# A change to a kernel

A Trainium2 kernel in raw Bass. Each change is traced through the code before it is run; then its result is given, and at the end why.

## The inputs

From the reference program:

~~~python
D_MODEL = 1024
BATCH = 1
SEQ = 256
DEPTH = 2
NORM_EPS = 1e-6
D_FF = 256 * ((8 * D_MODEL // 3 + 255) // 256)
CHUNK = 64
MIX_W = D_MODEL
M_DH = 64
M_W = MIX_W // 4
M_HEADS = M_W // M_DH
R_DH = 64
R_W = MIX_W // 4
R_HEADS = R_W // R_DH
ROPE_BASE = 10000.0
G_DH = 128
G_W = MIX_W - M_W - R_W
G_HEADS = G_W // G_DH
CONV_K = 4
IN_SIZES = (M_W, M_W, M_W, M_W, M_HEADS, M_HEADS,
            R_W, R_W, R_W, R_W,
            G_W, G_W, G_W, G_W, G_HEADS, G_HEADS)
IN_W = sum(IN_SIZES)
D_MIX = D_MODEL
GLA_HEADS = 4
GLA_WIDTH = D_MIX // 2
GLA_DV = GLA_WIDTH // GLA_HEADS
GLA_DK = GLA_DV // 2
GLA_GATE_RANK = 16
GLA_GATE_NORMALIZER = 16.0
SGU_WIDTH = D_MIX - GLA_WIDTH
SGU_GROUPS = 4
SGU_GROUP_DIM = SGU_WIDTH // SGU_GROUPS
SGU_WINDOW = 128
COL_Q = GLA_HEADS * GLA_DK
COL_K = GLA_HEADS * GLA_DK
COL_V = GLA_WIDTH
COL_R = GLA_WIDTH
COL_A = GLA_GATE_RANK
COL_SU = SGU_WIDTH
COL_SV = SGU_WIDTH
PEER_HEADS = 8
PEER_NKEYS = 128
PEER_TOPK = 16
PEER_DQ = 256
def setup_inputs(seed=0):
    out = dict(first_inputs(seed))
    for name, value in second_inputs(seed + 1).items():
        if name != "x":
            out[name + "_2"] = value
    return out
def setup_inputs(seed=0):
    import zlib
    import numpy as np
    out = dict(_drawn_inputs(seed))
    spreads = {}
    factors = {'m_i_bias': 64.0,
     'm_out_norm': 4.452,
     'r_out_norm': 4.469,
     'g_out_norm': 3.413,
     'ffn2_norm': 3.595,
     'b_gate_2': 4.482,
     'gla_norm_g_2': 7.229,
     'sgu_ln_g_2': 7.656,
     'sgu_ln_b_2': 18.335,
     'sgu_b_2': 17.37}
    for name, (base, spread) in spreads.items():
        noise = np.random.default_rng([zlib.crc32(name.encode()), seed]).standard_normal(out[name].shape)
        drawn = base * np.exp(spread * noise) if base else spread * noise
        out[name] = __import__('jax').numpy.asarray(drawn.astype(out[name].dtype))
    for name, factor in factors.items():
        out[name] = (out[name] * factor).astype(out[name].dtype)
    return out
~~~

## The kernel

This version passes the check below. Parts that the changes do not touch are left out, as marked.

~~~python
from contextlib import ExitStack
import numpy as np
import concourse.bass as bass
from concourse import mybir
F32 = mybir.dt.float32
U32 = mybir.dt.uint32
F32R = mybir.dt.float32r
F16 = mybir.dt.float16
ALU = mybir.AluOpType
ACT = mybir.ActivationFunctionType
AX_X = mybir.AxisListType.X
P = 128
D = 1024
T = 256
NB = T // P
DC = D // P
DEPTH = 2
D_FF = 2816
FT = D_FF // P
# ... lines 20 to 22 left out
NKEYS = 128
# ... lines 24 to 30 left out
LEVELS = 7
# ... lines 32 to 40 left out
C_ID, C_TRI, C_ONE, C_IOTA = 0, 128, 256, 384
C_N = C_IOTA + 128
C_RET, C_COS, C_SIN, C_N1 = 0, 1024, 1088, 1152
# ... lines 44 to 77 left out
    for part, stages in parts:
# ... lines 79 to 85 left out
def build_program(nc, x, stream, consts, consts1, levels, p1, p2, swt, wa, wgu, rows1, rows2, rows3, out):
    ctx = ExitStack()
    with ctx:
        def sem(name):
            return ctx.enter_context(nc.semaphore(name))
# ... lines 91 to 101 left out
        xcs = at("xsp", place, [P, DC, 2, T], F32R)
        xsp = xcs.rearrange("p c s t -> p s c t")
# ... lines 104 to 110 left out
        acts = at("acts", place + 8192 + 4 * 1536, [P, 4, P])
# ... lines 112 to 116 left out
        hsp = at("hsp", place, [P, 2, 2, T], F32R)
# ... lines 118 to 128 left out
        st = at("st", place, [P, 32])
# ... lines 130 to 138 left out
        ACC = [ctx.enter_context(nc.psum_tensor(f"acc{i}", [P, 512], F32)) for i in range(4)]
        ident = cst[:, C_ID:C_ID + 128]
# ... lines 141 to 158 left out
        masks = area(LEVELS, P)
        def lvl(n):
            return masks[:, n, :]
# ... lines 162 to 164 left out
        cst1 = area(C_N1)
# ... lines 166 to 169 left out
        tok = area(NB, 1792)
# ... lines 171 to 195 left out
        rope = area(NB, 512)
        ropt = area(4, 512)
# ... lines 198 to 203 left out
        NT = area(4, NB, P)
        XI = area(8, P)
# ... lines 206 to 219 left out
        TI = over(xs[:, 0:1, :], "p (a t) -> p a t", a=8, t=P)
        WI = over(xs[:, 1:2, :], "p (a t) -> p a t", a=8, t=P)
# ... lines 222 to 227 stand in the diff
        swt_sb = area(4, P)
        wa_sb = area(DC, 16)
# ... lines 230 to 254 left out
        job_done = sem("job_done")
        tok_taken = sem("tok_taken")
# ... lines 257 to 290 left out
        act_low = sem("act_low")
        xsp_high = sem("xsp_high")
        rows_free = sem("rows_free")
        side_free = sem("side_free")
        named = {}
        def ev(name):
            if name not in named:
                named[name] = sem(name)
            return named[name]
        def halves(a, n):
            if len(a.shape) == 3:
                a = a.rearrange("p m t -> p (m t)")
            return a.rearrange("p (k r s) -> p k r s", r=2, s=1 << n)
        class Group:
            def __init__(self, part, name):
                self.k, self.j, self.u = BASE[part, name]
            def bank(self, q):
                return W[(self.k + q) % 4]
            def claim(self, pe, q, it=0):
                n = (self.k + q) // 4
                if n > 0:
                    pe.wait_ge(bank_free[(self.k + q) % 4], n + it)
            def ready(self, eng, q):
                eng.wait_ge(job_done, self.j + q + 1)
            def ready_unit(self, eng, i, it=0):
                eng.wait_ge(unit_done, self.u + i + 1 + it)
            def free(self, ins, q):
                ins.then_inc(bank_free[(self.k + q) % 4], 1)
            def freed(self, eng, q, it=0):
                eng.wait_ge(bank_free[(self.k + q) % 4], (self.k + q) // 4 + 1 + it)
            def unit(self, pe, i, it=0):
                n = self.u + i
                pe.wait_ge(low_done, n + 1 + it)
                return wsp[:, n % SPLIT, :, :]
        class Pairs(Group):
            def bank(self, c):
                return W[(self.k + c // 2) % 4][:, T * (c % 2):T * (c % 2) + T]
            def both(self, c):
                return W[(self.k + c // 2) % 4][:, :]
            def free(self, ins, c, n=1):
                ins.then_inc(bank_free[(self.k + c // 2) % 4], n)
            def freed(self, eng, c):
                eng.wait_ge(bank_free[(self.k + c // 2) % 4], (self.k + c // 2) // 4 + 1 + c % 2)
# ... lines 334 to 342 left out
        class Splitter:
            def __init__(self, eng, high):
                self.eng, self.high, self.next = eng, high, 0
            def one(self, n, it=0, body=6):
                src, dst = ring[:, n % RING, :], wsp[:, n % SPLIT, :, :]
                if self.high:
# ... lines 349 to 351 left out
                    self.eng.activation(dst[:, 0, :], src, ACT.Copy).then_inc(high_done, 1)
# ... lines 353 to 356 left out
            def upto(self, n):
                while self.next <= min(n, UNITS - 1):
                    self.one(self.next)
                    self.next += 1
        TILES = 2 * DEPTH * FT
# ... lines 362 to 375 left out
        def _(sp):
# ... lines 377 to 395 left out
            def act_out(U, l, j, q, it=0):
# ... lines 397 to 400 left out
                else:
                    sp.dma_start(second_rows[l][j][:, P:T], acts[:, j % 4, :]).then_inc(acts_slot[j % 4], 16)
            def second_back(l, j, it=0):
                if j >= 4:
                    sp.wait_ge(gated, NKEYS * l + j - 3 + it * UNITS_BODY)
# ... lines 406 to 454 left out
        def serve(pool, a, times=1):
            for _ in range(times):
                served[0] += 1
                pool.wait_ge(ev("square_ready"), served[0])
                pool.tensor_tensor(a, a, mhalf.broadcast_to(a.shape), ALU.pow).then_inc(ev("rsqrt_ready"), 1)
        def pool_mix1(pool, step, part, l):
            serve(pool, st[:, 2:3])
            serve(pool, st[:, 3:4])
            pool.wait_ge(ev("mrow_ready"), l + 1)
            pool.dma_start(row_dram[l], mrow[0:4, :]).then_inc(rows_out, 16)
            serve(pool, kn)
# ... lines 466 to 482 stand in the diff
                    .then_inc(zeroed, 16)
            pool.wait_ge(ev("conv_silu"), 3 * l + 3)
# ... lines 485 to 487 left out
            for _ in range(2):
# ... lines 489 to 491 left out
        def _(pool):
# ... lines 493 to 499 left out
            for l in range(DEPTH):
                serve(pool, st[:, 2:3])
                serve(pool, st[:, 3:4])
                if l == 0:
                    pool.dma_start(masks, levels[LEVELS:2 * LEVELS].rearrange("n p t -> p n t")).then_inc(const_in, 16)
                    pool.dma_start(cst1, consts1).then_inc(const_in, 16)
                    pool.dma_start(pr2[:, :, :], p2.rearrange("l p n -> p l n")).then_inc(const_in, 16)
                    pool.wait_ge(const_in, 48)
                    load_rows(rows2[0, 0], rows2[0, 1])
# ... lines 509 to 514 stand in the diff
            serve(pool, st[:, 3:4])
# ... lines 516 to 523 stand in the diff
                pool.wait_ge(rows_free, 3 * l + 1)
                load_rows(rows3[l, 0], rows3[l, 1])
                pool.wait_ge(ev("bc_ready"), l + 1)
                for m in range(LEVELS + 1):
                    s = 1 << m
                    if m >= 2:
                        pool.wait_ge(ev("lv_exp"), (LEVELS + 1) * l + m - 1)
# ... lines 531 to 548 left out
                with pool.Fori(0, POOL_LOWS // RING) as it:
                    for n in range(first, first + RING):
                        pool.wait_ge(high_done, n + 1 + RING * it)
                        dst = wsp[:, n % SPLIT, :, :]
                        pool.tensor_tensor(dst[:, 1, :], ring[:, n % RING, :], dst[:, 0, :].bitcast(F32), ALU.subtract)                            .then_inc(low_done, 1)
# ... lines 554 to 563 left out
                pool.wait_ge(scattered, ROUND * PH * (l + 1))
                pool.wait_ge(g_done, GROUPS * (l + 1))
                pool.dma_start(h, saved).then_inc(h_back, 16)
# ... lines 567 to 572 stand in the diff
        def _(pe):
            PARTS = ((0, 0), (0, 1), (1, 0))
            def busy_bank(G, q, n):
                G.claim(pe, q)
                for _ in range(n):
                    pe.matmul(G.bank(q)[:, :], lhsT=xsp[:, 0, 6, 0:128],
# ... lines 579 to 598 left out
            def norm_xT(part, src, first, second, busy, between=None):
# ... lines 600 to 611 left out
                if between is not None:
                    acc_claim(pe, between)
                    for _ in range(5):
                        pe.matmul(ACC[0][:, :], lhsT=xsp[:, 0, 6, 0:128],
                                  rhs=xcs[:, 4, :, :].rearrange("p s t -> p (s t)"), start=True, stop=True)
                for c in range(DC):
                    if c == 0:
                        pe.wait_ge(ev(second[0]), second[1])
                    elif c == DC // 2:
# ... lines 621 to 626 stand in the diff
                busy_bank(G, 3, busy)
                for q in range(n):
# ... lines 629 to 634 left out
                    mm.then_inc(job_done, 1)
                return G
            def down_unit(G, i, act, first, last, it=0):
                w = G.unit(pe, i, it)
                for b in range(NB):
                    order = [(m, n) for n in range(2) for m in range(3)] if last else [(m, n) for m in range(3) for n in range(2)]
                    for m, n in order:
                        pa, pw = PARTS[m]
                        mm = pe.matmul(ACC[2 * b + n][:, :], lhsT=act[:, pa, 128 * b:128 * b + 128],
                                       rhs=w[:, pw, 512 * n:512 * n + 512],
                                       start=(first and m == 0), stop=(last and m == 2))
                        if last and m == 2 and n == 0:
                            mm.then_inc(ev("half_block"), 1)
# ... lines 648 to 657 stand in the diff
                            mm = pe.matmul(ACC[2 * b + n][:, :], lhsT=acts[u][:, pa, 128 * b:128 * b + 128],
                                           rhs=ws[u][:, pw, 512 * n:512 * n + 512], start=False, stop=(u == 1 and m == 2))
                            if u and m == 2 and n == 0:
                                mm.then_inc(ev("half_block"), 1)
                        if b:
                            mm.then_inc(unit_done, 1)
                        elif u:
                            mm.then_inc(ev("first_block"), 1)
            def ffn(part, n, tiles):
# ... lines 667 to 673 left out
                def down(t, first, last, it=0):
                    pe.wait_ge(act_low, tiles + t + 1 + 2 * it)
# ... lines 676 to 689 left out
            def mix1(part, l):
# ... lines 691 to 698 left out
                def tokens(t):
# ... lines 700 to 702 left out
                    elif i == 0 and g >= 2:
                        pe.wait_ge(tok_taken, 8 * l + 2 * (g - 1))
# ... lines 705 to 721 left out
                mm.then_inc(job_done, 1)
# ... lines 723 to 729 left out
                mm.then_inc(job_done, 1)
# ... lines 731 to 739 left out
                pe.matmul(o[:, 20:24], lhsT=ones, rhs=cg[:, 1, 4:8], start=True, stop=True).then_inc(job_done, 1)
# ... lines 741 to 746 left out
                mm.then_inc(job_done, 1)
                def head_sums(name, sq_):
# ... lines 749 to 754 left out
                    mm.then_inc(job_done, 1)
# ... lines 756 to 758 left out
                def spread(name, src, first, n):
                    G = Group(part, name)
                    for q in range(2):
# ... lines 762 to 767 left out
                        mm.then_inc(job_done, 1)
# ... lines 769 to 776 left out
                mm.then_inc(job_done, 1)
# ... lines 778 to 782 left out
                mm.then_inc(job_done, 1)
                def pair_products(name, first):
                    G = Group(part, name)
                    for q in range(2):
# ... lines 787 to 793 left out
                        mm.then_inc(job_done, 1)
# ... lines 795 to 800 left out
                bb, inv0 = Group(part, "bb"), Group(part, "inv0")
                n8 = NT.rearrange("p h b t -> p (h b) t")
                for half in range(2):
                    bb.freed(pe, half)
                    inv0.claim(pe, half)
                    for m in range(4):
                        mm = pe.transpose(inv0.bank(half)[:, 128 * m:128 * m + 128], n8[:, 4 * half + m, :], ident)
                    mm.then_inc(job_done, 1)
                tokens(0)
# ... lines 810 to 846 stand in the diff
                        i = 2 * n + q
                        G.claim(pe, q)
                        for b in range(NB):
                            t = slice(128 * b, 128 * b + 128)
                            pe.transpose(G.bank(q)[:, 128 * b:128 * b + 128], cT[:, 4 + i, t], ident)
                            mm = pe.transpose(G.bank(q)[:, 256 + 128 * b:384 + 128 * b], cT[:, 8 + i, t], ident)
                        mm.then_inc(job_done, 1)
                def head_scores(name, qk, q0, k0, pair):
# ... lines 855 to 857 left out
                    for b in range(NB):
                        for i in (2 * pair, 2 * pair + 1):
# ... lines 860 to 863 left out
                            else:
                                pe.matmul(G.bank(i)[:, 256:384], lhsT=kh[:, 128:256], rhs=qh[:, 128:256],
                                          start=True, stop=True).then_inc(job_done, 1)
                def head_out(name, p, v, n, of):
                    G, scores = Group(part, name), Group(part, of)
                    for b in range(NB):
# ... lines 870 to 877 left out
                        mm.then_inc(job_done, 1)
# ... lines 879 to 911 left out
                pe.wait_ge(ev("rope_ready"), l + 1)
                for q in range(4):
# ... lines 914 to 918 left out
                    mm.then_inc(job_done, 1)
                pe.wait_ge(tok_taken, 8 * l + 4)
# ... lines 921 to 932 left out
                def heads(name, pairs):
# ... lines 934 to 939 left out
                    mm.then_inc(job_done, 1)
# ... lines 941 to 946 left out
                pe.wait_ge(tok_taken, 8 * l + 6)
# ... lines 948 to 963 left out
                pe.wait_ge(tok_taken, 8 * (l + 1))
                G = Group(part, "wout0")
                for c in range(4):
                    Y0.freed(pe, c)
                    down_unit(G, c, xsp[:, :, c, :], c == 0, False)
                Y1 = make_xT(part, y, "yT1", ("y_ready", l + 1), 4, 4)
                G = Group(part, "wout1")
# ... lines 971 to 979 stand in the diff
                G.claim(pe, 0)
                pe.wait_ge(ev("wa_low"), l + 1)
                for c in range(DC):
                    X.freed(pe, c)
                    for m, (px, pw) in enumerate(PARTS):
                        mm = pe.matmul(G.bank(0)[0:16, 0:T], lhsT=w16[:, pw, 16 * c:16 * c + 16], rhs=xsp[:, px, c, :],
                                       start=(c == 0 and m == 0), stop=(c == DC - 1 and m == 2))
                mm.then_inc(job_done, 1)
                S, G, QK4 = G, Group(part, "logg"), Group(part, "tt")
                for q in range(4):
                    QK4.claim(pe, q)
                    product_unit(QK4, q, QK4.bank(q)[:, 0:T])
                    if q == 0:
# ... lines 993 to 998 left out
                        mm.then_inc(job_done, 1)
                K = Group(part, "tok")
                taken = 8 * (DEPTH + l)
                def tokens(t):
# ... lines 1003 to 1005 left out
                    elif i == 0 and g >= 2:
                        pe.wait_ge(tok_taken, taken + 2 * (g - 1))
# ... lines 1008 to 1016 left out
                def diagonal():
# ... lines 1018 to 1022 left out
                    for m in range(2):
                        for b in range(NB):
                            for odd in range(2):
# ... lines 1026 to 1029 left out
                                if m and b:
                                    mm.then_inc(job_done, 1)
                def level_products(n):
                    G = Group(part, f"lvl{n}")
                    pe.wait_ge(ev("lv_ready"), (LEVELS + 1) * l + n + 1)
                    G.claim(pe, 0)
                    G.claim(pe, 1)
                    for m in range(2):
                        for b in range(NB if n < LEVELS else 1):
                            for odd in range(2):
# ... lines 1040 to 1047 left out
                                if m and (b or n == LEVELS):
                                    mm.then_inc(job_done, 1)
# ... lines 1050 to 1058 left out
                pe.wait_ge(tok_taken, taken + 2)
                L.freed(pe, 0)
                L.freed(pe, 1)
                for b in range(NB):
# ... lines 1063 to 1069 left out
                    mm.then_inc(job_done, 1)
# ... lines 1071 to 1076 left out
                for b in range(NB):
# ... lines 1078 to 1081 left out
                    mm.then_inc(job_done, 1)
                pe.wait_ge(tok_taken, taken + 8)
                G = Group(part, "wout")
                for c in range(4):
                    Y0.freed(pe, c)
                    down_unit(G, c, ysp[:, :, c, :], c == 0, False)
                Y1 = make_xT(part, y, "yT1", ("y_ready", DEPTH + l + 1), 4, 4)
# ... lines 1089 to 1097 stand in the diff
                for q in range(16):
                    G.claim(pe, q)
# ... lines 1100 to 1103 left out
                for b in range(NB):
                    for i in range(PH):
# ... lines 1106 to 1114 left out
                        if b and i % 2:
                            mm.then_inc(job_done, 1)
# ... lines 1117 to 1129 left out
                mm.then_inc(job_done, 1)
# ... lines 1131 to 1148 left out
                def value_unit(i, first, last, it=None):
                    n = 0 if it is None else it
                    pe.wait_ge(act_low, n * 6 + (TILES + NKEYS * l + i + 1))
                    down_unit(G, i, hsp[:, i % 2, :, :], first, last, 6 * n)
                value_unit(0, True, False)
                value_unit(1, False, False)
                with pe.Fori(0, 20) as it:
                    for q in range(6):
# ... lines 1157 to 1164 stand in the diff
                mix1(f"mix1{l}", l)
                ffn(f"ffn2{l}", 3 * l + 3, (2 * l + 1) * FT)
            for l in range(DEPTH):
# ... lines 1168 to 1170 left out
        def _(act):
            step = Chain(act, act_step)
            split = Splitter(act, True)
            def xsp_highs(part, name, gain, first=0, n=DC, dst=xsp):
                G = Group(part, name)
                for q in range(n):
                    c = first + q
                    G.ready(act, q)
                    act.activation(dst[:, 0, c, :], G.bank(q)[:, 0:T], ACT.Copy,
                                   scale=1.0 if gain is None else gain[:, c:c + 1]).then_inc(xsp_high, 1)
            def x_highs(part, gain):
                G = Pairs(part, "xT")
                for c in range(0, DC, 2):
                    G.ready(act, c + 1)
                    if gain is not None:
                        for d in (c, c + 1):
                            act.activation(xsp[:, 0, d, :], G.bank(d), ACT.Copy, scale=gain[:, d:d + 1]).then_inc(xsp_high, 1)
# ... lines 1188 to 1198 left out
            def squares(before=None, ahead=None):
                for b in range(NB):
                    if b and ahead is not None:
                        split.upto(ahead)
                    for n in range(2):
# ... lines 1204 to 1212 left out
                        act.activation(xs[:, b, s], h[:, b, s], ACT.Square, scale=1.0 / 32,
                                       accum_out=st[:, 8 + 2 * b + n:9 + 2 * b + n]).then_inc(ev("sumsq_half"), 1)
# ... lines 1215 to 1223 left out
            def ffn(part, l, gain, before, tiles):
# ... lines 1225 to 1236 left out
                def high(t, it=0):
# ... lines 1238 to 1240 left out
                    act.activation(hsp[:, t % 2, 0, :], prod[:, t % 2, :], ACT.Copy).then_inc(act_high, 1)
# ... lines 1242 to 1259 left out
            def mix1(part, l):
                act.wait_ge(const_in, 48)
                act.activation(w16[:, 0, :], pr1[:, l, P_W16:P_W16 + 128], ACT.Copy).then_inc(ev("w16_high"), 1)
# ... lines 1263 to 1327 left out
                K = Group(part, "tok")
                def turned(n):
# ... lines 1330 to 1337 stand in the diff
                        o = ACC[2 * (g % 2) + b]
                        if g == 0:
                            ins = act.activation(tok[:, b, 256:768], o[:, :], ACT.Copy)
                        elif g == 1:
                            act.activation(vaug[:, b, :, 0:64], o[:, 0:256].rearrange("p (h d) -> p h d", h=4), ACT.Copy)
                            ins = act.activation(tok[:, b, 0:256], o[:, 256:512], ACT.Sigmoid)
# ... lines 1344 to 1348 left out
                        ins.then_inc(tok_taken, 1)
                def keys_values(n):
# ... lines 1351 to 1354 left out
                    for q in range(2):
                        i = 2 * n + q
                        G.ready(act, q)
                        act.activation(kd[:, i, :], G.bank(q)[:, 0:128], ACT.Copy, scale=kel[:, i:i + 1])
                        for b in range(NB):
                            act.activation(kbe[:, i, b, :], G.bank(q)[:, 128 * b:128 * b + 128], ACT.Copy,
                                           scale=kfac[:, b, i:i + 1])
# ... lines 1362 to 1370 stand in the diff
                       .then_inc(ev("ew_ready"), 1)
# ... lines 1372 to 1384 stand in the diff
                turned(4)
                split.upto(K.u + 12)
                G = Group(part, "rtr")
                for q in range(4):
                    G.ready(act, q)
# ... lines 1390 to 1425 left out
            def mix2(part, l):
                act.wait_ge(ev("wa_in"), 16 * (l + 1))
                act.activation(w16[:, 0, :], wa_sb.rearrange("p c n -> p (c n)"), ACT.Copy).then_inc(ev("wa_high"), 1)
# ... lines 1429 to 1444 left out
                def decays(m):
                    act.wait_ge(ev("diff_ready"), (LEVELS + 1) * l + m + 1)
                    if m >= 2:
                        act.wait_ge(ev("lv_ready"), (LEVELS + 1) * l + m - 1)
                    act.activation(lv_e[:, m % 2], dff[:, m % 2], ACT.Exp, scale=1.0 / 16.0).then_inc(ev("lv_exp"), 1)
                def taken(g):
                    func, at = ((ACT.Copy, 0), (ACT.Silu, 512), (ACT.Gelu, 1536), (ACT.Gelu, 1024))[g]
                    K.ready_unit(act, 4 * g + 3)
                    for b in range(NB):
                        act.activation(tok2[:, b, at:at + 512], ACC[2 * (g % 2) + b][:, :], func).then_inc(tok_taken, 1)
# ... lines 1455 to 1474 left out
            def peer(part, l):
# ... lines 1476 to 1511 left out
                def stage(j, it=0):
                    act.wait_ge(gated, it * 6 + (NKEYS * l + j + 1))
# ... lines 1514 to 1556 left out
        def _(dve):
# ... lines 1558 to 1640 left out
            def ffn(part, l, gain, tiles):
# ... lines 1642 to 1649 left out
                def up(t, it=0):
# ... lines 1651 to 1655 left out
                    if tiles + t >= 2:
                        dve.wait_ge(act_low, tiles + t - 1 + 2 * it)
                    tt(prod[:, t % 2, :], usum, sil[:, t % 2, :], ALU.mult).then_inc(prod_done, 1)
                def low(t, it=0):
                    dve.wait_ge(prod_done, tiles + t + 1 + 2 * it)
                    dve.wait_ge(act_high, tiles + t + 1 + 2 * it)
                    tt(hsp[:, t % 2, 1, :], prod[:, t % 2, :], hsp[:, t % 2, 0, :].bitcast(F32), ALU.subtract)\
                        .then_inc(act_low, 1)
# ... lines 1664 to 1705 left out
            def mix1(part, l):
# ... lines 1707 to 1745 left out
                tt(el, gl, cs[:, :, 4:8], ALU.subtract).then_inc(ev("gcols_ready"), 1)
# ... lines 1747 to 1815 left out
                K = Group(part, "tok")
                def halves(name):
                    G = Group(part, name)
                    for half in range(2):
# ... lines 1820 to 1837 stand in the diff
                split.upto(K.u + 4)
                subtract(1)
                dve.wait_ge(bm_in, 16 * (l + 1))
                for a in range(4):
                    ins = ts(ew[:, a, 256:384], ew[:, a, 128:256], pk[:, 1, a:a + 1], 0.0, ALU.subtract, ALU.max)
# ... lines 1843 to 1852 left out
                tri4 = tri.unsqueeze(1).broadcast_to([P, 4, P])
                tt(ew[:, :, 0:128], ew[:, :, 0:128], tri4, ALU.mult)
                step(tt(ew[:, :, 256:384], ew[:, :, 256:384], tri4, ALU.mult))
                split.upto(K.u + 7)
# ... lines 1857 to 1872 stand in the diff
                masked(6)
                split.upto(K.u + 14)
                subtract(6)
# ... lines 1876 to 1905 left out
                head_norms(Group(part, "rout"), 0, 64, EPS1, lambda b: y[:, b, 256:512], lambda b: tok[:, b, 1024:1280],
                           (ropt[:, 2], ropt[:, 3]), ssq).then_inc(ev("half_y"), 1)
# ... lines 1908 to 1933 left out
            def layer_norm(n, part=None, last=None):
# ... lines 1935 to 1975 left out
                if part is None:
                    dve.memset(st[:, 31:32], 0.0).then_inc(side_free, 1)
# ... lines 1978 to 1994 left out
                dve.memset(st[:, 31:32], 0.0).then_inc(rows_free, 1)
                dve.memset(st[:, 30:31], 0.0).then_inc(ev("ln_ready"), 1)
            def mix2(part, l):
# ... lines 1998 to 2021 left out
                def level(n):
                    dve.wait_ge(ev("lv_exp"), (LEVELS + 1) * l + n + 1)
# ... lines 2024 to 2034 left out
                def gather(n):
                    G = Group(part, f"lvl{n}")
                    s = 1 << n
                    for odd in range(2):
# ... lines 2039 to 2042 left out
                        else:
                            o = G.bank(odd)[:, 0:256].rearrange("p (h k s) -> p h k s", h=4, s=s)
                            mask = lvl(n).rearrange("p (k r s) -> p k r s", r=2, s=s)[:, :, 1, :]
                            to = at_[:, odd].rearrange("p h (k r s) -> p h k r s", r=2, s=s)[:, :, :, 1, :]
# ... lines 2047 to 2059 left out
                dve.tensor_copy(st[:, 29:30], ident[:, 0:1]).then_inc(ev("at_ready"), 1)
# ... lines 2061 to 2064 left out
                dve.wait_ge(tok_taken, base + 4)
# ... lines 2066 to 2117 left out
            def peer(part, l):
# ... lines 2119 to 2197 left out
                dve.memset(st[:, 31:32], 0.0).then_inc(acc_free, 1)
# ... lines 2199 to 2269 left out
                def gate(j, it=0):
                    dve.wait_ge(back_in[j % 4], 16 * (NKEYS // 4) * l + 16 * (j // 4 + 1) + 48 * it)
                    a = arena[:, bass.ds(it * (12 * T) + j * T, T)]
                    tt(a, a, back[j % 4], ALU.mult).then_inc(gated, 1)
                def low(j, it=0):
                    dve.wait_ge(act_high, it * 12 + (TILES + NKEYS * l + j + 1))
                    tt(hsp[:, j % 2, 1, :], arena[:, bass.ds(it * (12 * T) + j * T, T)],
                       hsp[:, j % 2, 0, :].bitcast(F32), ALU.subtract).then_inc(act_low, 1)
# ... lines 2278 to 2301 left out
                dve.memset(st[:, 31:32], 0.0).then_inc(side_free, 1)
# ... lines 2303 to 2316 left out
def tables():
# ... lines 2318 to 2322 left out
    masks = np.zeros((LEVELS, P, P), np.float32)
    for n in range(LEVELS):
        s = 1 << n
# ... lines 2326 to 2331 stand in the diff
        for b in range(2):
            rel = i[None, :] + 128.0 * b - i[:, None]
# ... lines 2334 to 2348 left out
def lay_out(v):
    units = np.empty((UNITS, P, 1024), np.float32)
    first = {n: u for n, (_, _, u) in BASE.items()}
    def put(part, name, a, i=0, step=1):
# ... lines 2353 to 2366 left out
    wa = np.zeros((DEPTH, P, DC, 16), np.float32)
# ... lines 2368 to 2392 left out
        wa[l] = s[4].reshape(DC, P, 16).transpose(1, 0, 2)
# ... lines 2394 to 2426 left out
~~~

## The check

Each version is built for the chip and then run in the instruction-level simulator with its race detector on. The run must end, and the outputs must be finite and agree with the reference within bounds. A version can fail by a data race, a semaphore race, a deadlock, NaN or inf, wrong values, a read of memory that it has not written, or a refusal by the build. The simulator fills memory that was never written with NaN and refuses most reads of bytes that still belong to an earlier tile.

## Change 1, to the kernel above

~~~diff
--- before.py
+++ after.py
@@ -222,6 +222,11 @@
         u0 = over(rope[:, 0:1, :], "p (a t) -> p a t", a=4, t=P)
         uv1 = over(rope[:, 1:2, :], "p (a t) -> p a t", a=4, t=P)
         mo = over(vaug, "p (b h d) -> p b h d", b=NB, h=4, d=65)
+        XC = XI.rearrange("p (f e) t -> p f (e t)", f=2)[:, :, 0:128].rearrange("p f (g t) -> p f g t", g=2)
+        WC = WI.rearrange("p (f e) t -> p f (e t)", f=2)[:, :, 0:256].rearrange("p f (g t) -> p f g t", g=2)
+        NG, TG = (a.rearrange("p (f e) t -> p f (e t)", f=2)[:, :, 256:512].rearrange("p f (a t) -> p f a t", a=4) for a in (WI, XI))
+        def side(a, n, odd):
+            return a.rearrange("p (k r s) -> p k r s", r=2, s=1 << n)[:, :, odd, :]
         wT = tok[:, 0, 256:768].rearrange("p (a t) -> p a t", a=4)
         S1 = tok[:, 1, 256:768].rearrange("p (a t) -> p a t", a=4)
         used[0] = mark
@@ -466,17 +471,6 @@
             pool.wait_ge(rows_out, 16 * (l + 1))
             pool.dma_start(ew[:, :, 0:T], row_dram[l].partition_broadcast(P)).then_inc(bm_in, 16)
             serve(pool, qn)
-            pool.wait_ge(tok_taken, 8 * l + 2)
-            qk = tok[:, :, 256:768].rearrange("p b (h m j) -> p b h m j", h=8, m=2)
-            ro = rope.rearrange("p b (h m j) -> p b h m j", h=8, m=2)
-            cos = cst1[:, C_COS:C_COS + 64].rearrange("p (b j) -> p b j", b=NB).unsqueeze(2).broadcast_to([P, NB, 8, 32])
-            sin = cst1[:, C_SIN:C_SIN + 64].rearrange("p (b j) -> p b j", b=NB).unsqueeze(2).broadcast_to([P, NB, 8, 32])
-            r4 = [ropt[:, m, :].rearrange("p (b h j) -> p b h j", b=NB, h=8) for m in range(4)]
-            for m, (half, table) in enumerate(((0, cos), (1, sin), (0, sin), (1, cos))):
-                ins = pool.tensor_tensor(r4[m], qk[:, :, :, half, :], table, ALU.mult)
-            step(ins)
-            pool.tensor_tensor(ro[:, :, :, 0, :], r4[0], r4[1], ALU.subtract)
-            pool.tensor_tensor(ro[:, :, :, 1, :], r4[2], r4[3], ALU.add).then_inc(ev("rope_ready"), 1)
             to_clear = second_dram[l].rearrange("(r k p t) o -> r p k (t o)", r=ZEROED, p=P, t=T)
             for r in range(ZEROED):
                 pool.dma_start(to_clear[r][:, :, 0:P], back0[:, 0:P].unsqueeze(1).broadcast_to([P, NKEYS // ZEROED, P]))\
@@ -509,6 +503,9 @@
                 pool_mix1(pool, step, f"mix1{l}", l)
                 serve(pool, st[:, 2:3])
                 serve(pool, st[:, 3:4])
+            def load_wa(l):
+                pool.wait_ge(side_free, l + 1)
+                pool.dma_start(wa_sb, wa[l]).then_inc(ev("wa_in"), 16)
             h_added(pool, f"mix1{DEPTH - 1}")
             pool.dma_start(final_row, rows1.partition_broadcast(P)).then_inc(side_in, 16)
             serve(pool, st[:, 2:3])
@@ -516,8 +513,8 @@
             serve(pool, moments[:, 0, 1:2])
             serve(pool, moments[:, 1, 1:2])
             for l in range(DEPTH):
-                pool.wait_ge(side_free, l + 1)
-                pool.dma_start(wa_sb, wa[l]).then_inc(ev("wa_in"), 16)
+                if l == 0:
+                    load_wa(0)
                 pool.dma_start(swt_sb, swt[l]).then_inc(side_in, 16)
                 pool.dma_start(masks, levels[0:LEVELS].rearrange("n p t -> p n t")).then_inc(side_in, 16)
                 pool.dma_start(wgu_sb, wgu[l]).then_inc(side_in, 16)
@@ -567,6 +564,8 @@
                 for s in range(4):
                     pool.wait_ge(acts_slot[s], 16 * (l + 1) * spills(s))
                 load_rows(rows2[2 * l + 2, 0], rows2[2 * l + 2, 1])
+                if l + 1 < DEPTH:
+                    load_wa(l + 1)
                 serve(pool, moments[:, 0, 1:2])
                 serve(pool, moments[:, 1, 1:2])
         @block.tensor
@@ -621,6 +620,9 @@
                         pe.wait_ge(ev(second[0]), second[1] + 1)
                     pe.transpose(G.bank(c)[:, 128:256], src[:, 1, 128 * c:128 * c + 128], ident)\
                       .then_inc(job_done, 1)
+                if between is not None:
+                    for _ in range(11):
+                        pe.matmul(ACC[0][:, 0:128], lhsT=ident, rhs=ident, start=True, stop=True)
                 return G
             def make_xT(part, src, name, count, first=0, n=DC, busy=0):
                 G = Group(part, name)
@@ -648,10 +650,13 @@
                     if last and b == 0:
                         mm.then_inc(ev("first_block"), 1)
                 mm.then_inc(unit_done, 1)
-            def last_units(G, i, acts):
-                ws = [G.unit(pe, i, 0), G.unit(pe, i + 1, 0)]
+            def last_units(G, i, acts, made):
+                ws = []
                 for b in range(NB):
                     for u in range(2):
+                        if b == 0:
+                            made(u)
+                            ws.append(G.unit(pe, i + u, 0))
                         order = [(m, n) for n in range(2) for m in range(3)] if u else [(m, n) for m in range(3) for n in range(2)]
                         for m, n in order:
                             pa, pw = PARTS[m]
@@ -810,37 +815,55 @@
                 pe.wait_ge(ev("gsqq_ready"), l + 1)
                 head_sums("qsum", gsqq)
                 def turn(n):
-                    made = inv0 if n == 0 else Group(part, f"add{n}")
                     G = Group(part, f"turn{n}")
+                    if n == LEVELS - 2:
+                        for r in range(2):
+                            Group(part, f"add{n}").freed(pe, r)
                     for half in range(2):
-                        made.freed(pe, half)
+                        if n < LEVELS - 2:
+                            pe.wait_ge(ev("tg_ready"), 10 * l + 2 * n + half + 1)
                         G.claim(pe, half)
-                        for m in range(4):
-                            mm = pe.transpose(G.bank(half)[:, 128 * m:128 * m + 128], TI[:, 4 * half + m, :], ident)
+                        if n < LEVELS - 2:
+                            for p in range(2):
+                                mm = pe.transpose(G.bank(half)[:, 128 * p:128 * p + 128],
+                                                  TG[:, half, 2 * p:2 * p + 2, :].rearrange("p a t -> p (a t)"), ident)
+                        else:
+                            for m in range(4):
+                                mm = pe.transpose(G.bank(half)[:, 128 * m:128 * m + 128], TI[:, 4 * half + m, :], ident)
                         mm.then_inc(job_done, 1)
                 def mul(n):
                     made = inv0 if n == 1 else Group(part, f"add{n - 1}")
                     G = Group(part, f"mul{n}")
+                    if n < LEVELS - 1:
+                        pe.wait_ge(ev("ng_ready"), (LEVELS - 2) * l + n)
                     for half in range(2):
                         made.freed(pe, half)
+                    for half in range(2):
                         G.claim(pe, half)
                         for m in range(4):
                             a = 4 * half + m
-                            mm = pe.matmul(G.bank(half)[:, 128 * m:128 * m + 128], lhsT=n8[:, a, :], rhs=TI[:, a, :],
-                                           start=True, stop=True)
+                            p, r = (m // 2, 64 * (m % 2)) if n < LEVELS - 1 else (m, 64)
+                            mm = pe.matmul(G.bank(half)[r:r + 64, 64 * p:64 * p + 64], lhsT=NG[:, half, m, :] if n < LEVELS - 1 else n8[:, a, 64:128],
+                                           rhs=side(TI[:, a, :], n, 0), start=True, stop=True)
                         mm.then_inc(job_done, 1)
                 def add(n):
                     masked, turned, G = Group(part, f"mul{n}"), Group(part, f"turn{n - 1}"), Group(part, f"add{n}")
-                    lhs, rhs = (WI, XI) if n < LEVELS - 1 else (XI, WI)
                     for half in range(2):
                         masked.freed(pe, half)
                         turned.freed(pe, half)
                         G.claim(pe, half)
-                        for m in range(4):
-                            a = 4 * half + m
-                            mm = pe.matmul(G.bank(half)[:, 128 * m:128 * m + 128], lhsT=lhs[:, a, :], rhs=rhs[:, a, :],
-                                           start=True, stop=True)
-                        mm.then_inc(job_done, 1)
+                    for pair in range(4):
+                        for r in range(2):
+                            a = 2 * pair + r
+                            if n < LEVELS - 1:
+                                s = slice(64 * r, 64 * r + 64)
+                                mm = pe.matmul(G.bank(r)[:, 64 * pair:64 * pair + 64], lhsT=WC[s, pair // 2, pair % 2, :],
+                                               rhs=XC[s, pair // 2, pair % 2, :], start=True, stop=True)
+                            else:
+                                mm = pe.matmul(G.bank(r)[0:64, 64 * pair:64 * pair + 64], lhsT=XI[64:128, a, 0:64],
+                                               rhs=WI[64:128, a, 64:128], start=True, stop=True)
+                            if pair == 3:
+                                mm.then_inc(job_done, 1)
                 def keys_values(n):
                     G = Group(part, f"gtr{n}")
                     for q in range(2):
@@ -971,9 +994,7 @@
                 for c in range(2):
                     Y1.freed(pe, c)
                     down_unit(G, c, xsp[:, :, 4 + c, :], False, False)
-                for c in range(2, 4):
-                    Y1.freed(pe, c)
-                last_units(G, 2, (xsp[:, :, 6, :], xsp[:, :, 7, :]))
+                last_units(G, 2, (xsp[:, :, 6, :], xsp[:, :, 7, :]), lambda u: Y1.freed(pe, 2 + u))
             def mix2(part, l):
                 X = norm_xT(part, h, ("ln_first", 2 * l + 1), ("ln_half", 4 * l + 1), 10 if l else 30, part)
                 G = Group(part, "small")
@@ -1089,9 +1110,7 @@
                 for c in range(4, 6):
                     Y1.freed(pe, c - 4)
                     down_unit(G, c, xsp[:, :, c, :], False, False)
-                for c in range(6, 8):
-                    Y1.freed(pe, c - 4)
-                last_units(G, 6, (xsp[:, :, 6, :], xsp[:, :, 7, :]))
+                last_units(G, 6, (xsp[:, :, 6, :], xsp[:, :, 7, :]), lambda u: Y1.freed(pe, 2 + u))
             def peer(part, l):
                 X = norm_xT(part, h, ("ln_first", 2 * l + 2), ("ln_half", 4 * l + 3), 10, part + "s")
                 G = Group(part, "tt")
@@ -1157,8 +1176,8 @@
                         value_unit(2 + q, False, False, it)
                 for q in range(122, 126):
                     value_unit(q, False, False)
-                pe.wait_ge(act_low, TILES + NKEYS * (l + 1))
-                last_units(G, 126, (hsp[:, 0, :, :], hsp[:, 1, :, :]))
+                last_units(G, 126, (hsp[:, 0, :, :], hsp[:, 1, :, :]),
+                           lambda u: pe.wait_ge(act_low, TILES + NKEYS * l + 127 + u))
             pe.wait_ge(first_in, 32)
             for l in range(DEPTH):
                 ffn(f"ffn1{l}", 3 * l + 1, 2 * l * FT)
@@ -1330,8 +1349,22 @@
                     G = Group(part, f"turn{n}")
                     for half in range(2):
                         G.ready(act, half)
-                        G.free(act.activation(WI[:, 4 * half:4 * half + 4, :].rearrange("p a t -> p (a t)"),
-                                              G.bank(half)[:, :], ACT.Copy), half)
+                        if n < LEVELS - 2:
+                            G.free(act.activation(WC[:, half].rearrange("p g t -> p (g t)"), G.bank(half)[:, 0:256], ACT.Copy), half)
+                        else:
+                            G.free(act.activation(WI[:, 4 * half:4 * half + 4, :].rearrange("p a t -> p (a t)"),
+                                                  G.bank(half)[:, :], ACT.Copy), half)
+                def odd_rows(n):
+                    if n == 1:
+                        for half in range(2):
+                            Group(part, "bb").freed(act, half)
+                    else:
+                        Group(part, f"mul{n - 1}").ready(act, 1)
+                    for half in range(2):
+                        ins = act.activation(NG[:, half].rearrange("p a (k s) -> p a k s", s=1 << n),
+                                             NT.rearrange("p h b t -> p (h b) t")[:, 4 * half:4 * half + 4, :]
+                                             .rearrange("p a (k r s) -> p a k r s", r=2, s=1 << n)[:, :, :, 1, :], ACT.Copy)
+                    ins.then_inc(ev("ng_ready"), 1)
                 def taken(g):
                     K.ready_unit(act, 4 * g + 3)
                     for b in range(NB):
@@ -1362,9 +1395,11 @@
                             ins = act.activation(vb[:, i, b, :], G.bank(q)[:, 256 + 128 * b:384 + 128 * b], ACT.Copy,
                                                  scale=bet[:, b, i:i + 1])
                         G.free(ins, q)
+                odd_rows(1)
                 split.upto(K.u + 3)
                 turned(0)
                 split.upto(K.u + 4)
+                odd_rows(2)
                 for q in range(2):
                     act.wait_ge(ev("ew_made"), 2 * l + q + 1)
                     act.activation(ew[:, 2 * q:2 * q + 2, :], ew[:, 2 * q:2 * q + 2, :], ACT.Exp, scale=-1.0)\
@@ -1372,13 +1407,17 @@
                 split.upto(K.u + 5)
                 turned(1)
                 split.upto(K.u + 6)
+                odd_rows(3)
                 taken(0)
                 keys_values(0)
                 split.upto(K.u + 7)
                 turned(2)
+                split.upto(K.u + 8)
+                odd_rows(4)
                 split.upto(K.u + 9)
                 turned(3)
                 split.upto(K.u + 10)
+                odd_rows(5)
                 taken(1)
                 keys_values(1)
                 split.upto(K.u + 11)
@@ -1820,18 +1859,51 @@
                         G.ready(dve, half)
                         yield G, half, G.bank(half)[:, :].rearrange("p (a t) -> p a t", a=4), slice(4 * half, 4 * half + 4)
                 def masked(n):
-                    for G, half, o, a in halves(f"mul{n}"):
-                        G.free(tt(XI[:, a, :], o, lvl(n).unsqueeze(1).broadcast_to([P, 4, P]), ALU.mult), half)
+                    G = Group(part, f"mul{n}")
+                    for half in range(2):
+                        G.ready(dve, half)
+                        if n < LEVELS - 1:
+                            o = G.bank(half)[:, 0:128].rearrange("p (g t) -> p g t", g=2)
+                            G.free(tt(XC[:, half], o, lvl(n)[:, 0:64].unsqueeze(1).broadcast_to([P, 2, 64]), ALU.mult), half)
+                        else:
+                            o = G.bank(half)[64:128, 0:256].rearrange("p (a t) -> p a t", a=4)
+                            G.free(dve.tensor_copy(XI[64:128, 4 * half:4 * half + 4, 0:64], o), half)
+                qk = tok[:, :, 256:768].rearrange("p b (h m j) -> p b h m j", h=8, m=2)
+                ro = rope.rearrange("p b (h m j) -> p b h m j", h=8, m=2)
+                turns = [cst1[:, c:c + 64].rearrange("p (b j) -> p b j", b=NB).unsqueeze(2).broadcast_to([P, NB, 8, 32])
+                         for c in (C_COS, C_SIN)]
+                r4 = [ropt[:, m, :].rearrange("p (b h j) -> p b h j", b=NB, h=8) for m in range(4)]
+                def rope_products(first, end):
+                    dve.wait_ge(tok_taken, 8 * l + 2)
+                    for m in range(first, end):
+                        tt(r4[m], qk[:, :, :, (0, 1, 0, 1)[m], :], turns[(0, 1, 1, 0)[m]], ALU.mult)
+                def odd_columns(G, n):
+                    for half in range(2):
+                        G.freed(dve, half)
+                    for half in range(2):
+                        dve.tensor_copy(TG[:, half].rearrange("p a (k s) -> p a k s", s=1 << n),
+                                        TI[:, 4 * half:4 * half + 4, :].rearrange("p a (k r s) -> p a k r s", r=2, s=1 << n)[:, :, :, 1, :])\
+                            .then_inc(ev("tg_ready"), 1)
                 def subtract(n):
-                    buf = TI if n < LEVELS - 1 else WI
-                    for G, half, o, a in halves(f"add{n}"):
-                        if n == LEVELS - 1:
-                            Group(part, "turn5").freed(dve, half)
-                        G.free(tt(buf[:, a, :], buf[:, a, :], o, ALU.subtract), half)
+                    G = Group(part, f"add{n}")
+                    for r in range(2):
+                        G.ready(dve, r)
+                        if n < LEVELS - 1:
+                            o = G.bank(r)[:, 0:256].rearrange("p (a k s) -> p a k s", a=4, s=1 << n)
+                            to = TI.rearrange("p (a e) (k r s) -> p e a k r s", e=2, r=2, s=1 << n)[:, r, :, :, 0, :]
+                        else:
+                            for half in range(2):
+                                Group(part, "turn5").freed(dve, half)
+                            o = G.bank(r)[0:64, 0:256].rearrange("p (a t) -> p a t", a=4)
+                            to = WI.rearrange("p (a e) t -> p e a t", e=2)[0:64, r, :, 64:128]
+                        G.free(tt(to, to, o, ALU.subtract), r)
+                    if n < LEVELS - 2:
+                        odd_columns(G, n + 1)
                 split.upto(K.u + 2)
                 for G, half, o, a in halves("inv0"):
                     step(tt(XI[:, a, :], o, lvl(0).unsqueeze(1).broadcast_to([P, 4, P]), ALU.mult))
                     G.free(tt(TI[:, a, :], ident.unsqueeze(1).broadcast_to([P, 4, P]), XI[:, a, :], ALU.subtract), half)
+                odd_columns(Group(part, "inv0"), 1)
                 split.upto(K.u + 3)
                 rsqrt_sums("qsum", qn, 128.0)
                 masked(1)
@@ -1857,16 +1929,21 @@
                 masked(3)
                 split.upto(K.u + 8)
                 subtract(3)
+                rope_products(0, 2)
                 G = Group(part, "msc")
                 for i in range(4):
                     G.ready(dve, i)
                     G.free(tt(pm[:, i, :], G.bank(i)[:, 0:384], ew[:, i, :], ALU.mult), i)
                 split.upto(K.u + 9)
                 masked(4)
+                rope_products(2, 4)
                 split.upto(K.u + 10)
                 subtract(4)
                 split.upto(K.u + 11)
                 masked(5)
+                step(dve.memset(st[:, 31:32], 0.0))
+                tt(ro[:, :, :, 0, :], r4[0], r4[1], ALU.subtract)
+                tt(ro[:, :, :, 1, :], r4[2], r4[3], ALU.add).then_inc(ev("rope_ready"), 1)
                 split.upto(K.u + 12)
                 subtract(5)
                 split.upto(K.u + 13)
@@ -2326,6 +2403,9 @@
         m = (i[:, None] // (2 * s) == i[None, :] // (2 * s)) & (i[:, None] % (2 * s) < s) & (i[None, :] % (2 * s) >= s)
         masks[n] = m
     masks = np.concatenate([masks, masks.transpose(0, 2, 1)])
+    for n in range(1, LEVELS):
+        masks[LEVELS + n] = 0.0
+        masks[LEVELS + n, :, 0:64] = (i[:, None] % 64 >> n) == (i[None, 0:64] >> n)
     c1 = np.zeros((P, C_N1), np.float32)
     for a in range(4):
         lg = np.log1p(-np.exp2(-5.0 - a))
~~~

### Trace

1. The hunks in order.
- Views `XC`, `WC`, `NG`, `TG` are laid over XI and WI, and `side` is added.
- Pool loses the rope block and its wait on `tok_taken`.
- `load_wa` is defined, called at l == 0, and called for layer 1 before the two `moments` serves.
- `norm_xT` gains 11 matmuls into ACC[0].
- `last_units` takes `made(u)`, which changes its three callers.
- PE `turn`, `mul`, `add` are compacted, with new waits on `tg_ready` and `ng_ready`.
- ACT `turned` writes WC, and `odd_rows(1..5)` is added.
- DVE `masked`, `odd_columns`, `subtract` are rewritten and the rope arithmetic arrives there.
- The host tables replace masks LEVELS+1 to LEVELS+6.

2. Do the views collide? Each half of XI is 4*128 = 512 columns. XC takes 0:128 and TG 256:512. In WI, WC takes 0:256 and NG 256:512. The pieces are disjoint within each half.

3. Algebra at n = 1. `mul` uses `lhsT=NG[:, half, m, :]`, the 64 odd columns of N, and `rhs=side(TI[:, a, :], n, 0)`, the 64 even columns of T. The output is 64x64 at partitions 64*(m%2), columns 64*(m//2). For m = 3 that is partitions 64:128, columns 64:128. `masked` reads `G.bank(half)[:, 0:128]`, all of it written. The mask `(i % 64 >> n) == (j >> n)` keeps a compact odd row with the even column of the same block of 2s. `%` binds before `>>`, and the shift needs an integer `i`, whose definition is left out.

4. `add`: for a = 2*pair + r, `WC[s, pair//2, pair%2, :]` should be odd columns of T, transposed. `turn` transposes TG heads 2p and 2p+1 together, so row 64*r + t is odd column t of head 2p+r in that half. For pair = 3, r = 1, a = 7: half 1, g = 1, partitions 64:128. XC uses the same indices. The product is T[:, odd] X, 128x64, at `bank(r)[:, 64*pair]`, and `subtract` views heads as "(a e)" with e = r. This agrees with the old masked update, where only even columns changed.

5. Can the two row tiles meet in one PSUM bank? r = 0 uses partitions 0:64 as K, r = 1 uses 64:128. The Trainium skill's PSUM page says different row tiles must not write one bank together. They write `G.bank(0)` and `G.bank(1)`, so they do not. Job increments come at pair 3, r = 0 then r = 1, matching `G.ready(dve, r)`. In `mul` both outputs have K = 128, so there is one row tile.

6. Last level, n = 6. `mul` writes `[64:128, 64m:64m+64]` from `n8[:, a, 64:128]`. The copy moves `[64:128, 0:256]` into `XI[64:128, ..., 0:64]` and starts at partition 64 on both sides. `add` contracts XI and WI rows 64:128 into rows 0:64, and `subtract` changes `WI[0:64, heads, 64:128]`. WI holds T transposed; before the last merge T is block diagonal, so only that corner changes. The dropped mask covered the whole quadrant. Columns 0:256 are all written by four pairs, so no unwritten PSUM is read.

7. `tg_ready` counts: `odd_columns(1)` after inv0, then n+1 for n = 1..4, five calls of two increments, 10 per layer. `turn(n)`, n = 0..4, waits for 10l + 2n + half + 1. The top is 10l + 10. `ng_ready`: five per layer, and `mul(n)` waits for 5l + n. Both agree.

8. TG reuse: `odd_columns(n+1)` overwrites what `turn(n-1)` read. It follows `subtract(n)`, which needs add(n), which waits for `turned.freed`. Its reads of TI follow `G.freed(dve, half)` for both banks. For inv0 the same waits cover XI, because `G.free` sits on the instruction that reads XI.

9. NG reuse: `odd_rows(n)` waits for `Group(part, f"mul{n - 1}").ready(act, 1)`, the finish of its last reader. `odd_rows(1)` waits for both halves of bb, the wait inv0 also uses for NT. WC is rewritten by `turned(n)` after turn(n), issued behind add(n), and matmuls complete in order. `turned(5)` overwrites NG after mul(5). XC is rewritten only after the next mul is ready, which is behind the preceding add. Whether xs[:, 1] has an older reader at `odd_rows(1)` rests on lines left out.

10. Can the new ACT waits hang? `odd_rows(2)` follows units up to K.u+4 and needs mul(1); DVE runs `masked(1)` before `split.upto(K.u + 4)`, so mul(1) does not await later units. `odd_rows(4)` needs mul(3), consumed before unit 8; `odd_rows(5)` needs mul(4), consumed before unit 10. `taken(0)` and `taken(1)` now follow odd_rows(3) and odd_rows(5), while PE needs `tok_taken` 8l+2 from group 2, unit 8, and 8l+4 from its wait behind the `rtr` transposes. No cycle shows; PE's call list is left out.

11. Rope on DVE: `rope_products` waits for `tok_taken` 8l+2, the wait the removed block had. Products pair (half 0, cos), (1, sin), (0, sin), (1, cos), as before. `step(dve.memset(...))` follows all four on a FIFO engine before the dependent reads, and `rope_ready` still rises once per layer. wT and S1 overlay the qk columns: is qk read before they are written? They rest on the inverse, whose `subtract(6)` is later on DVE than both product calls. cst1 shares `const_in` with the masks, which need the full 48.

12. Pool after the removal: the clearing DMAs start earlier and read back0. The lost `tok_taken` wait guarded tok, which they do not touch. The writer of back0 is left out.

13. `load_wa(1)` waits for `side_free` 2 ahead of two `moments` serves, where the wait was formerly behind them. If the second increment came only from behind the waits for those serves in the layer norm served there, it would hang. A `side_free` increment also stands at the end of the last DVE section before the tables, after `low` in `peer`, plausibly the peer release. Its surroundings are left out, so this is a residual risk.

14. `last_units`: at b = 0, `made(0)` then unit i, `made(1)` then unit i+1. Peer waits for TILES + NKEYS*l + 127 and 128, equal to the i+1 rule of `value_unit` at 126 and 127. Both Y1 calls give indices 2 and 3, as before. `ws` has two entries before b = 1. The 11 matmuls write ACC[0] after `acc_claim(pe, between)` and its five earlier writes; the next real group there starts afresh.

15. Operand legality: `to` in subtract is [P, 4, k, s], three free dimensions, and the PSUM view agrees in shape. Only one DVE input is in PSUM. GpSimd gains no PSUM operand.

16. Weighing: no certain fault stands in the printed lines. The riskiest new access is the NG rewrite under `mul`, closed by the `ready(act, 1)` wait; the moved `side_free` wait is the main unseen hazard. The forecast is that the version passes.

Verdict before the run: it passes the check (chance of passing: 76 in 100).

### Result

The version passed the check.

## Why change 1 passed

A near version failed with a data race:

~~~text
RaceCondition: Single-core race (core 0)
WRITE(xsp_54) without proper synchronization with prior op READ(xsp_54) which is PE instruction #6054, but this WRITE is only synchronized with PE instructions through #6048.
Prior Instruction I-6834 :  PE Matmult out=[dt.float32@acc0_set:[[512, 128], [1, 512]]] in=[dt.float32r@xsp_54_set+2048:[[4096, 128], [1, 512]], dt.float32r@xsp_54_set+3072:[[4096, 128], [1, 128]]] start_tensor_calc=True stop_tensor_calc=True tile_size=(128, 128) tile_position=(0, 0) 
[cut]
~~~

From that version to this one:

~~~diff
--- before.py
+++ after.py
@@ -622,7 +622,6 @@
                       .then_inc(job_done, 1)
                 if between is not None:
-                    for _ in range(4):
-                        pe.matmul(ACC[0][:, :], lhsT=xsp[:, 0, 6, 0:128],
-                                  rhs=xcs[:, 4, :, :].rearrange("p s t -> p (s t)"), start=True, stop=True)
+                    for _ in range(11):
+                        pe.matmul(ACC[0][:, 0:128], lhsT=ident, rhs=ident, start=True, stop=True)
                 return G
             def make_xT(part, src, name, count, first=0, n=DC, busy=0):
~~~

The easiest place to break was the filler in `norm_xT`. The 11 matmuls come after the last transpose's `.then_inc(job_done, 1)` and carry no increment. A consumer that waits on `job_done` only for these transposes therefore learns nothing about their reads. This version is safe because they use `lhsT=ident, rhs=ident`, so they read no part of `xsp`. Their output stays in `ACC[0]`, claimed by `acc_claim(pe, between)`.

The near version issued four matmuls there on `xsp[:, 0, 6, 0:128]` and `xcs[:, 4, :, :]`. Those are element offsets 6*512 = 3072 and 4*512 = 2048, the two inputs in the message, with output `acc0`. The `xsp` write was ordered only through PE #6048, while the read was #6054. The writer is not named. It is likely a split of the transposed banks, such as the `xsp` activations in `x_highs`, released by `G.ready`.

The five `between` matmuls read the same bytes in the passing kernel. They are issued before the transposes of `src[:, 1, ...]`, whose later `job_done` increments cover them, since the Trainium skill's PSUM page has matmuls complete in program order. The deciding rule, that a write needs ordering after another engine's earlier read of the same bytes, comes from the message. Whether the near version's race would change any used value on a chip is not run.

The trace in hindsight. The forecast was right. Step 14 came closest: it closed the output side of the 11 matmuls with `acc_claim(pe, between)`, but never asked what they read or which increment covers those reads, which was the real risk. Steps 7 to 9 closed the new semaphore counts and the reuse of NG, TG, WC and XC soundly. Step 3 has one false phrase: `NG` is copied from `NT` in `odd_rows`, so it holds the odd columns of the transposed N, which are the odd rows of N, and not the odd columns of N. The rest of its algebra uses it rightly, as compact odd rows. Steps 3, 9, 10, 11, 12 and 13 rested partly on left-out lines: the type of `i`, the older reader of `xs[:, 1]`, PE's call order, the writers of wT and S1, the writer of back0, and the source of the second `side_free`. The pass settles these doubts for the simulator: no hang from the moved `load_wa(1)`, no race over NG or back0.

To carry over. When filler matmuls are added after the last increment of a group, check their input operands as well as their output bank: consumers released by that increment may overwrite whatever the fillers still read.
